# A change to a kernel

A Trainium2 kernel in raw Bass. Each change is traced through the code before it is run; then its result is given, and at the end why.

## The inputs

From the reference program:

~~~python
D_MODEL = 1024
BATCH = 1
SEQ = 2048
DEPTH = 1
DEC_BATCH = 8
DEC_SEQ = 4
PAST_LEN = 4096
PAGE_SIZE = 128
HEAD_DIM = 64
D_ATT = D_MODEL // 2
N_HEADS = D_ATT // HEAD_DIM
N_KV_HEADS = 2
IDX_HEADS = 4
IDX_DIM = 64
TOPK_MAX = 256
Q_BLOCK = 128
N_BUCKETS = 32
MAX_DISTANCE = 128
D_SSD = D_MODEL - D_ATT
SSD_HEAD_DIM = 64
SSD_HEADS = D_SSD // SSD_HEAD_DIM
SSD_GROUPS = 2
D_STATE = 64
CONV_W = 4
CONV_DIM = D_SSD + 2 * SSD_GROUPS * D_STATE
SSD_CHUNK = 128
N_EXPERT_GROUPS = 4
EXPERTS_PER_GROUP = 8
N_EXPERTS = N_EXPERT_GROUPS * EXPERTS_PER_GROUP
TOP_K_INNER = 2
D_EXPERT = D_MODEL // 2
ROW_BLOCK = 128
EPS = 1e-6
SPLIT_SIZES = (D_ATT, N_KV_HEADS * HEAD_DIM, N_KV_HEADS * HEAD_DIM, IDX_HEADS * IDX_DIM, IDX_DIM, IDX_HEADS, D_SSD, CONV_DIM, SSD_HEADS)
IN_DIM = D_ATT + 4 * N_KV_HEADS * HEAD_DIM // 2 + IDX_HEADS * IDX_DIM + IDX_DIM + IDX_HEADS + D_SSD + CONV_DIM + SSD_HEADS
kernel_name = 'hymba_dsa_ssd_hier_moe_step'
~~~

The reference program's inputs, by name, type and shape:

~~~text
x_prompt: float32 [1, 2048, 1024]
x_sample: float32 [8, 4, 1024]
cache_k: float32 [1, 320, 128, 2, 64]
cache_v: float32 [1, 320, 128, 2, 64]
cache_kidx: float32 [1, 320, 128, 64]
state_conv: float32 [1, 8, 3, 768]
state_ssm: float32 [1, 8, 8, 64, 64]
page_table: int32 [8, 32]
rel_bias: float32 [32, 8]
norm1_w: float32 [1, 1024]
w_in: float32 [1, 1024, 2380]
conv_w: float32 [1, 4, 768]
conv_b: float32 [1, 768]
dt_bias: float32 [1, 8]
a_log: float32 [1, 8]
d_skip: float32 [1, 8]
ssd_norm_w: float32 [1, 512]
w_out: float32 [1, 1024, 1024]
norm2_w: float32 [1, 1024]
w_router_group: float32 [1, 1024, 4]
b_router_group: float32 [1, 4]
w_router_expert: float32 [1, 1024, 32]
b_router_expert: float32 [1, 32]
w_gate: float32 [1, 32, 1024, 512]
w_up: float32 [1, 32, 1024, 512]
w_down: float32 [1, 32, 512, 1024]
norm_f_w: float32 [1024]
~~~

## The kernel

This version passes the check below. Parts that the changes do not touch are left out, as marked.

~~~python
from contextlib import ExitStack
import numpy as np
import concourse.bass as bass
from concourse import mybir
F32 = mybir.dt.float32
I32 = mybir.dt.int32
U32 = mybir.dt.uint32
BF16 = mybir.dt.bfloat16
ALU = mybir.AluOpType
ACT = mybir.ActivationFunctionType
AX = mybir.AxisListType
ds = bass.ds
# ... lines 13 to 15 left out
SEQ = 2048
DEC_B, DEC_T = 8, 4
DEC = DEC_B * DEC_T
# ... lines 19 to 25 left out
HEADS, KVH, IDXH = 8, 2, 4
# ... lines 27 to 32 left out
NEXP = 32
# ... lines 34 to 41 left out
GROUP = 4
# ... lines 43 to 45 left out
BITS = 31
FREE = 2
NEAR = 132
SHARE = 2
MINE = GROUP - SHARE
MASKN = GW * (NG - 1)
# ... lines 52 to 56 left out
def constants():
# ... lines 58 to 69 left out
    pad[:DEC, 3 * DEC:3 * DEC + DEC_B] = d[:, None] // DEC_T == np.arange(DEC_B)[None, :]
# ... lines 71 to 93 left out
    c["bit_f"] = np.broadcast_to(np.append(2.0 ** np.arange(BITS - 1, -1, -1), 0), (P, BITS + 1))
# ... lines 95 to 105 left out
ROWK = 8
PER = P * ROWK // PAGE
MG = NPAGE // PER
PSEG = PAST // MG
SEG = PSEG + DEC_T
def picks():
# ... lines 112 to 122 left out
    p["row_of"] = (r[:, None] // 32 == c[None, :] // 32) & (r[:, None] % DEC_T == c[None, :] % DEC_T)
    p["seq"] = r[:, None] % 32 // DEC_T == np.arange(DEC_B)[None, :]
# ... lines 125 to 131 left out
SHIFTS = np.arange(BITS - 1, -1, -1)
LATE = 24
BITROW = np.ascontiguousarray(np.broadcast_to(np.concatenate([1 << SHIFTS, [0], SHIFTS, [0]]).astype(np.int32), (P, 2 * (BITS + 1))))
class Alloc:
# ... lines 136 to 148 left out
    def sem(self, name):
        sem = self.nc.alloc_semaphore(name=f"{self.stage}_{name}")
        self.sems.append(sem)
        return sem
# ... lines 153 to 161 left out
SEARCH = ("sc", "U", "bits_i", "ub", "xb", "cand", "took", "lo16", "hi16", "cnt", "lim", "need", "low", "zero")
def search_state(a):
    t = {"sc": a.sb("sc", [P, MASKW]), "U": a.sb("U", [P, 2 * MASKN]), "bits_i": a.sb("bits_i", [P, 2 * (BITS + 1)], I32), "zero": a.sb("zero", [P, 1])}
    t.update({n: a.sb(n, [P, GROUP], I32) for n in ("ub", "xb", "cand", "took")})
    t.update({n: a.sb(n, [P, SHARE], I32) for n in ("lo16", "hi16")})
    t.update({n: a.sb(n, [P, GROUP]) for n in ("cnt", "lim", "need", "low")})
    return t
def project(nc, io, keep):
    with Alloc(nc, "pj") as a:
# ... lines 171 to 187 left out
        kid = a.sb("kid", [P, GROUP, HD])
        tap = a.sb("tap", [P, GW])
        xdec = tap[:, 0:CT * 7 * DEC_B].rearrange("p (m b j) -> p m b j", m=CT, j=7)
        dk, ctail, scst = x[:, 2, 0:CONV_DIM], x[0:3 * CT, 1, 0:P], x[0:3 * DEC_B, 3, 0:CONV_DIM]
        dprod = x[:, 1, 2 * P:2 * P + CT * DEC].rearrange("p (m b t) -> p m b t", m=CT, t=DEC_T)
        sc, U, bits_i, ub, xb, cand, took, lo16, hi16, cnt, lim, need, low, zero = (keep["se"][n] for n in SEARCH)
        rb, rb31 = a.sb("rb", [BUCKETS, HEADS]), a.sb("rb31", [BUCKETS, HEADS])
        rl = U[:, 0:IDXH * 512].rearrange("p (h n) -> p h n", h=IDXH)
        hits = [U[:, n * (MASKN // 2):(n + 1) * (MASKN // 2)].bitcast(BF16) for n in range(GROUP)]
# ... lines 197 to 212 left out
        sc_ok, cand_ok, acnt_ok, mask_ok, mask_st = (a.sem(n) for n in ("sc_ok", "cand_ok", "acnt_ok", "mask_ok", "mask_st"))
# ... lines 214 to 231 left out
        def keys(h, s):
            return GW * h + P * (s + 1)
        def row_of(h, s):
            at = sum(keys(h, j) for j in range(s))
            return sc[:, at:at + keys(h, s)]
# ... lines 237 to 245 left out
        def _(sp):
# ... lines 247 to 268 left out
            def store_masks(h):
                for s in range(GROUP):
                    sp.wait_ge(mask_ok, GROUP * h + s + 1)
                    sp.dma_start(io["mask"][GROUP * h + s][:, 0:keys(h, s)], row_of(h, s)).then_inc(mask_st, 16)
            for g in range(NG):
# ... lines 274 to 299 left out
                for s in range(GROUP):
# ... lines 301 to 305 left out
                    sp.dma_start(io["kidx_prompt"].rearrange("l b t d -> (l b t) d")[r0:r0 + P, :], kid[:, s, :]).then_inc(row_out_st[s], 16)
# ... lines 307 to 317 left out
            for b in range(DEC_B):
                sp.dma_start(io["conv_sample"][0, b], dk[3 * DEC + b * DEC_T + 1:3 * DEC + (b + 1) * DEC_T, :]).then_inc(last_out, 16)
            sp.wait_ge(last_out, 16 * (4 + DEC_B))
# ... lines 321 to 373 left out
        def _(v):
            v.memset(ssq[:], 0.0).then_inc(normed, 1)
            v.memset(cnt[:], 0.0)
# ... lines 377 to 406 left out
            def row_out(n, s, parts):
# ... lines 408 to 413 left out
                v.tensor_copy(kid[0:parts, s, :], src[0:parts, 256:320])
                v.tensor_scalar(keep["widx"][0:parts, n, :], src[0:parts, 320:324], 0.0625, None, ALU.mult)
                v.tensor_copy(keep["dtr"][0:parts, n, :], src[0:parts, 324:332]).then_inc(rw_free, 1)
            def index_scores(h, s):
                row = row_of(h, s)
# ... lines 419 to 425 left out
                        v.tensor_scalar(dst[:, P * s:wd], keep["before"], LOW, None, ALU.mult)
# ... lines 427 to 434 left out
            def count(h, tiles, op):
                for s in tiles:
                    v.tensor_scalar(hits[s][:, 0:keys(h, s)], row_of(h, s), cand[:, s:s + 1].bitcast(F32), None, op, ALU.add, accum_out=cnt[:, s:s + 1])
            def sign(h):
# ... lines 439 to 445 left out
                for s in by_vector(h):
                    v.memset(lim[:, s:s + 1], float(keys(h, s) - TOPK))
                for s in by_scalar(h):
                    v.memset(lim[:, s:s + 1], float(keys(h, s) - 2 * TOPK))
                v.drain()
                v.tensor_scalar(xb[:], cnt[:], float(TOPK), -1.0, ALU.is_lt, ALU.mult)
                v.drain()
            def steps(h, k0, k1):
                for k in range(k0, k1):
                    v.scalar_tensor_tensor(cand[:], ub[:], bits_i[:, k:k + 1], xb[:], ALU.bitwise_or, ALU.bitwise_xor)
                    v.drain().then_inc(cand_ok, 1)
                    count(h, by_vector(h), ALU.is_lt)
                    v.drain()
                    v.wait_ge(acnt_ok, BITS * h + k + 1)
                    v.tensor_tensor(took[:], cnt[:], lim[:], ALU.is_le)
                    v.drain()
                    shift = bits_i[:, BITS + 1 + k:BITS + 2 + k]
                    v.scalar_tensor_tensor(ub[:], took[:], shift, ub[:], ALU.logical_shift_left, ALU.bitwise_or)
                    v.drain()
            def masks(h):
# ... lines 466 to 471 left out
                v.tensor_scalar(took[:, mine], cnt[:, mine], float(TOPK), None, ALU.is_ge)
# ... lines 473 to 493 left out
                v.tensor_scalar(need[:], cnt[:], -1.0, float(TOPK), ALU.mult, ALU.add)
                v.drain()
                for s in range(GROUP):
                    n = keys(h, s)
                    drop_mask(v, row_of(h, s), cand[:, s:s + 1].bitcast(F32), need[:, s:s + 1], low[:, s:s + 1],
# ... lines 499 to 511 left out
            for g in range(NG):
# ... lines 513 to 521 left out
                for m in range(14):
                    if g:
                        steps(h, *steps_beside(g, m))
# ... lines 525 to 530 left out
                for s in range(GROUP):
# ... lines 532 to 536 left out
                    if g:
                        steps(h, *steps_rows(g, s))
# ... lines 539 to 544 left out
            v.tensor_copy(xdec[:, :, :, 0:3], cm[1][:, 0:CT * 3 * DEC_B].rearrange("p (m b j) -> p m b j", m=CT, j=3)).then_inc(st_copied, 1)
            last = sum(BESIDE[NG - 1]) + sum(ROWS[NG - 1])
            steps(NG - 2, last, last + 4)
# ... lines 548 to 563 left out
            each = [P, CT, DEC_B, DEC_T]
# ... lines 565 to 575 left out
            assert last + 4 == LATE
        @block.scalar
        def _(act_e):
# ... lines 579 to 581 left out
            def squares(g, subs, groups):
                for s in range(subs):
                    act_e.drain()
                    act_e.wait_ge(x_in[s], 64 * g + 64)
                    for h in range(groups):
                        part = slice(256 * h, 256 * h + 256)
                        act_e.activation(junk[:, part], x[:, s, part], ACT.Square, accum_out=ssq[:, 4 * s + h:4 * s + h + 1]).then_inc(sq, 1)
            def evac(g, m):
# ... lines 590 to 593 left out
                scale = 1.0
                if m < 4:
                    scale = HD ** -0.5
# ... lines 597 to 599 left out
                elif m == 4:
                    dst = keep["kT"][:, t0:t0 + GW]
                elif m < 7:
                    dst = qis[:, m - 5, :]
                elif m == 7:
# ... lines 605 to 610 left out
                act_e.activation(dst, src, ACT.Copy, scale=scale).then_inc(cm_free, 1)
# ... lines 612 to 628 left out
            def steps(h, k0, k1):
                for k in range(k0, k1):
                    act_e.wait_ge(cand_ok, BITS * h + k + 1)
                    for s in by_scalar(h):
                        act_e.activation(hits[s][:, 0:keys(h, s)], row_of(h, s), ACT.Sign, bias=cand[:, s:s + 1].bitcast(F32),
                                         scale=-1.0, accum_out=cnt[:, s:s + 1])
                    act_e.drain().then_inc(acnt_ok, 1)
            squares(0, GROUP, 4)
            for g in range(NG):
# ... lines 638 to 640 left out
                for m in range(14):
# ... lines 642 to 653 left out
                    if g:
                        steps(h, *steps_beside(g, m))
                silu(g, CT - 2)
                silu(g, CT - 1)
                for s in range(GROUP):
                    z_copy(g * GROUP + s, s)
                    if g:
                        steps(h, *steps_rows(g, s))
            last = sum(BESIDE[NG - 1]) + sum(ROWS[NG - 1])
            steps(NG - 2, last, last + 2)
            steps(NG - 2, last + 2, last + 4)
            n = NG * GROUP
            act_e.wait_ge(d_done, 1)
            act_e.activation(dk[0:DEC, 0:512].rearrange("p (m g d) -> p g m d", g=2, d=HD), rw[0][0:DEC, :].rearrange("p (g m d) -> p g m d", g=2, d=HD), ACT.Copy,
                             scale=HD ** -0.5).then_inc(d_copied, 1)
# ... lines 669 to 677 left out
        def _(pe):
# ... lines 679 to 695 left out
            def chunk(g, m, width_, k0=0, k1=KD):
                u = use_chunk(g, m)
                starts, cols = chan_cols(m)
                if k0 == 0:
                    pe.wait_ge(cm_free, u + 1)
                for k in range(k0, k1):
# ... lines 702 to 704 left out
                if k1 == KD:
# ... lines 706 to 768 left out
            for m in range(CT):
                mm = pe.transpose(cm[1][:, 3 * DEC_B * m:3 * DEC_B * (m + 1)], scst[:, m * P:(m + 1) * P], ident[0:3 * DEC_B, 0:3 * DEC_B])
# ... lines 771 to 792 left out
def ssd_prompt(nc, io, keep):
    with Alloc(nc, "sp") as a:
# ... lines 795 to 797 left out
        after = a.sb("after", [P, P])
# ... lines 799 to 844 left out
        def _(sp):
# ... lines 846 to 861 left out
            for c in range(NC):
                if 2 <= c < 2 + DEC_B:
# ... lines 864 to 919 left out
        def _(s):
# ... lines 921 to 942 left out
            def squares(c, b):
                for g in range(2):
# ... lines 945 to 947 left out
                    s.activation(junk[:], y[:, b, 4 * g:4 * g + 4, :], ACT.Square, accum_out=ssq[:, g:g + 1]).then_inc(sq_ok, 1)
# ... lines 949 to 964 left out
        def _(v):
# ... lines 966 to 1008 left out
            def scale(c, b):
# ... lines 1010 to 1023 left out
            def chunk(j, b, begins, ends):
# ... lines 1025 to 1043 left out
                if not ends:
                    scale(c + 1, 1 - b)
# ... lines 1046 to 1051 left out
            scale(0, 0)
# ... lines 1053 to 1112 left out
                for h in range(SSD_H):
                    if h % 4 == 0:
                        pe.wait_ge(w_ok, 2 * c + 3 + h // 4)
                    mm2 = pe.matmul(pyd[:, h * HD:(h + 1) * HD], dec[:, b, h, :], xdt[:, b, h, :], start=True, stop=True)
                mm2.then_inc(yd_ok, 1)
            segments(0)
            turn(0, 0, 0)
            with pe.Fori(0, NC // 2 - 1) as j:
                for b in range(2):
                    chunk(j, b, False)
            chunk(NC // 2 - 1, 0, False)
            chunk(NC // 2 - 1, 1, True)
            pe.wait_ge(s_new, NC + 1)
            S2 = S[:].rearrange("p (c h) d -> p c (h d)", c=2)
            pe.transpose(px[:, 0:P], S2[:, 0, :], ident).then_inc(fin_t, 1)
            pe.transpose(pb[0][:, 0:P], S2[:, 1, :], ident).then_inc(fin_t, 1)
PSEG = PAST // 4
SEG = PSEG + DEC_T
FIRST_STEPS = 3
FIRST_KEYS = 5
def search_keys(i):
    return GW * (NG - 2) + P * (i + 1)
def store_states(sp, io, keep, n):
    for b in (2 * n, 2 * n + 1):
        for c in range(2):
            sp.dma_start(io["ssm_sample"][0, b].rearrange("(g c h) p n -> c (h p) g n", g=2, c=2)[c],
                         keep["raw"][:, b, c, :].rearrange("q (g n) -> q g n", g=2)).then_inc(keep["smp_st"], 16)
def ssd_sample(nc, io, keep):
    with Alloc(nc, "sd") as a:
        R, B8, T = DEC, DEC_B, DEC_T
        ones = a.sb("ones", [R, P])
        nup = a.sb("nup", [R, R])
        dskip = a.sb("dskip", [R, SSD_H])
        normw = a.sb("normw", [R, 512])
        raw, yo = keep["raw"], keep["yo"]
        S = a.sb("S", [P, B8, 256])
        pick, idx, kid = keep["pick"], keep["idx"], keep["kid"]
        ptb = a.sb("ptb", [P, B8 * NPAGE], I32)
        ptf = a.sb("ptf", [P, B8 * MG, PER])
        pts = a.sb("pts", [P, B8 * MG])
        sc, U, bits_i, ub, xb, cand, took, lo16, hi16, cnt, lim, need, low, zero = (keep["se"][n] for n in SEARCH)
        hits = [U[:, n * (MASKN // 2):(n + 1) * (MASKN // 2)].bitcast(BF16) for n in range(GROUP)]
        cmask = a.sb("cmask", [P, B8, R])
        brow = a.sb("brow", [R, P])
        brm = a.sb("brm", [R, B8, P])
        dAb = a.sb("dAb", [R, B8, SSD_H])
        tri = a.sb("tri", [R, SSD_H, R])
        dec = a.sb("dec", [R, SSD_H, R])
        cdec = a.sb("cdec", [P, B8 * 4])
        acs, rest, wend, eacs = (a.sb(n, [R, SSD_H]) for n in ("acs", "rest", "wend", "eacs"))
        xdt, xw, xD, y = (a.sb(n, [R, SSD_H, HD]) for n in ("xdt", "xw", "xD", "y"))
        junk, ssq, ms, rstd = a.sb("junk", [R, 256]), a.sb("ssq", [R, 2]), a.sb("ms", [R, 2]), a.sb("rstd", [R, 2])
        tb = [a.ps(f"tb{n}") for n in range(4)]
        px, pb, pg, pyo = (a.ps(n) for n in ("px", "pb", "pg", "pyo"))
        par_in, prep_v, smalls, sums, rows_ok, seg_ok, s_turned, s_copied, exps, segexp, scaled, w_ok, yo_ok, yd_ok, st_ok, s_new, y_raw, sq_ok, ms_ok, pow_ok, y_ok, o_turned, o_copied, pick_in, pt_in, idx_ok, cand_ok, acnt_ok, y_half = (
            a.sem(n) for n in ("par_in", "prep_v", "smalls", "sums", "rows_ok", "seg_ok", "s_turned", "s_copied", "exps", "segexp",
                               "scaled", "w_ok", "yo_ok", "yd_ok", "st_ok", "s_new", "y_raw", "sq_ok", "ms_ok", "pow_ok", "y_ok", "o_turned",
                               "o_copied", "pick_in", "pt_in", "idx_ok", "cand_ok", "acnt_ok", "y_half"))
        block = a.block()
        def row_of(i):
            at = sum(search_keys(n) for n in range(i))
            return sc[:, at:at + search_keys(i)]
        iview = io["cache_kidx"].rearrange("l n (r k) d -> (l n r) (k d)", k=ROWK)
        cd = keep["dec"]
        upto, same, nafter, inb = cd[0:R, 0:R], cd[0:R, R:2 * R], cd[0:R, 2 * R:3 * R], cd[0:R, 3 * R:3 * R + B8]
        dt, dA = keep["dt"][0:R, TILES, :], keep["dA"][0:R, TILES, :]
        xd = keep["xactd"]
        @block.sync
        def _(sp):
            sp.dma_start(ptb[:], io["page_table"].rearrange("b n -> (b n)").unsqueeze(0).to_broadcast([P, B8 * NPAGE])).then_inc(pt_in, 16)
            sp.dma_start(pick[:], io["pick"]).then_inc(pick_in, 16)
            for t, name in ((dskip, "d_skip"), (normw, "ssd_norm_w")):
                sp.dma_start(t[:], io[name][0:1, :].to_broadcast([R, t.shape[1]])).then_inc(par_in, 16)
            for n in range(2):
                sp.wait_ge(o_copied, n + 1)
                store_states(sp, io, keep, n)
            sp.wait_ge(y_ok, 1)
            sp.dma_start(io["cat"][SEQ:TOK, 512:D], yo[:]).then_inc(keep["smp_st"], 16)
            sp.wait_ge(par_in, 32)
            sp.wait_ge(o_copied, 4)
        @block.gpsimd
        def _(pool):
# ... lines 1195 to 1200 stand in the diff
        @block.scalar
        def _(s):
            def step(k):
                s.wait_ge(cand_ok, k + 1)
                for i in range(MINE, GROUP):
                    s.activation(hits[i][:, 0:search_keys(i)], row_of(i), ACT.Sign, bias=cand[:, i:i + 1].bitcast(F32), scale=-1.0, accum_out=cnt[:, i:i + 1])
                s.drain().then_inc(acnt_ok, 1)
            s.wait_ge(smalls, 1)
            s.activation(wend[:], rest[:], ACT.Exp)
            s.activation(eacs[:], acs[:], ACT.Exp).then_inc(exps, 1)
            for g in range(2):
                gs = slice(HD * g, HD * g + HD)
                ins = s.activation(cdec[gs, :].rearrange("p (b h) -> p b h", h=4), pyo[gs, 16:80].rearrange("p (b h) -> p b h", h=SSD_H)[:, :, 4 * g:4 * g + 4], ACT.Exp)
            ins.then_inc(exps, 1)
            for n in range(4):
                s.wait_ge(s_turned, n + 1)
                s.activation(S[:, 2 * n:2 * n + 2, :], tb[n][:].rearrange("p (b q) -> p b q", q=256), ACT.Copy).then_inc(s_copied, 1)
            s.wait_ge(rows_ok, 1)
            s.activation(brow[:], pb[0:R, 0:P], ACT.Copy).then_inc(exps, 1)
            s.wait_ge(seg_ok, 1)
            s.activation(dec[:], pg[0:R, 0:256].rearrange("p (h i) -> p h i", i=R), ACT.Exp).then_inc(segexp, 1)
            step(0)
            for k in range(1, FIRST_STEPS):
                step(k)
            s.wait_ge(y_raw, 1)
            for g in range(2):
                s.drain()
                s.activation(junk[:], y[:, 4 * g:4 * g + 4, :], ACT.Square, accum_out=ssq[:, g:g + 1]).then_inc(sq_ok, 1)
# ... lines 1229 to 1232 left out
        def _(v):
            def begin(k):
                v.scalar_tensor_tensor(cand[:], ub[:], bits_i[:, LATE + k:LATE + k + 1], xb[:], ALU.bitwise_or, ALU.bitwise_xor)
                v.drain().then_inc(cand_ok, 1)
                for i in range(MINE):
                    v.tensor_scalar(hits[i][:, 0:search_keys(i)], row_of(i), cand[:, i:i + 1].bitcast(F32), None, ALU.is_lt, ALU.add, accum_out=cnt[:, i:i + 1])
                v.drain()
            def end(k):
                v.wait_ge(acnt_ok, k + 1)
                v.tensor_tensor(took[:], cnt[:], lim[:], ALU.is_le)
                v.drain()
                v.scalar_tensor_tensor(ub[:], took[:], bits_i[:, BITS + 1 + LATE + k:BITS + 2 + LATE + k], ub[:], ALU.logical_shift_left, ALU.bitwise_or)
# ... lines 1245 to 1264 left out
            v.tensor_scalar(idx[:].rearrange("p b m -> p (b m)"), pts[:], float(PAGE // ROWK), pick[:, PK["row"][0]:PK["row"][1]], ALU.mult, ALU.add).then_inc(idx_ok, 1)
# ... lines 1266 to 1357 left out
def score_sample(nc, io, keep):
    with Alloc(nc, "ss") as a:
        B, T = DEC_B, DEC_T
        pick, kid, kid_in = keep["pick"], keep["kid"], keep["kid_in"]
        qib = a.sb("qib", [P, B, 32])
        wsel = a.sb("wsel", [DEC, MG, 32])
        wrow = a.sb("wrow", [P, B])
        KI = a.sb("KI", [P, 2, MG, 512])
        sw = a.sb("sw", [P, 2, PSEG])
        shw = a.sb("shw", [P, B, P])
        swt = a.sb("swt", [P, B, T])
        x, idx = keep["xs"], keep["idx"]
        sc, U, bits_i, ub, xb, cand, took, lo16, hi16, cnt, lim, need, low, zero = (keep["se"][n] for n in SEARCH)
        hits = [U[:, n * (MASKN // 2):(n + 1) * (MASKN // 2)].bitcast(BF16) for n in range(GROUP)]
        eq, cum = U[:, 0:MASKN], U[:, MASKN:2 * MASKN]
        G2 = NG - 2
        K0 = FIRST_STEPS
        TB = [a.ps(f"TB{n}") for n in range(2)]
        SB = a.ps("SB", [P, 2, 512])
        X = a.ps("X", [P, 2, 512])
        M = a.ps("M")
        names = ("w_ok", "wp_ok", "wr_ok", "q_ok", "t_ok", "t_cp", "s_ok", "tail_ok", "r_ok", "tr_ok", "shw_ok", "sum_ok", "x_ok", "st", "cand_ok", "acnt_ok", "mask_ok", "mask_st")
        sm = {n: a.sem(n) for n in names}
        block = a.block()
        keys = search_keys
        def row_of(i):
            at = sum(keys(n) for n in range(i))
            return sc[:, at:at + keys(i)]
        iview = io["cache_kidx"].rearrange("l n (r k) d -> (l n r) (k d)", k=ROWK)
        @block.sync
        def _(sp):
            for n in range(2, 4):
                store_states(sp, io, keep, n)
            for i in range(GROUP):
                sp.wait_ge(sm["mask_ok"], i + 1)
                sp.dma_start(io["mask"][GROUP * G2 + i][:, 0:keys(i)], row_of(i)).then_inc(sm["mask_st"], 16)
            sp.wait_ge(sm["mask_st"], 16 * GROUP)
            sp.wait_ge(keep["smp_st"], 16 * (1 + 2 * DEC_B))
        @block.gpsimd
# ... lines 1397 to 1427 stand in the diff
        def _(v):
            v.memset(qib[:], 0.0)
            v.memset(wsel[:], 0.0)
            v.memset(swt[:], 0.0)
            v.drain()
            for h in range(IDXH):
                v.tensor_tensor(wsel[:, :, T * h:T * h + T], bc(keep["t_mod"][0:DEC, :].unsqueeze(1), [DEC, MG, T]),
                                bc(keep["widx"][0:DEC, TILES, h:h + 1].unsqueeze(1), [DEC, MG, T]), ALU.mult)
            v.drain().then_inc(sm["w_ok"], 1)
            for half in range(2):
                for h in range(IDXH):
                    hs = slice(HD * (h % 2), HD * (h % 2) + HD)
                    v.tensor_copy(qib[HD * half:HD * half + HD, :, T * h:T * h + T], keep["qiTd"][hs, h // 2, :].rearrange("p (b t) -> p b t", t=T))
            v.drain().then_inc(sm["q_ok"], 1)
            v.wait_ge(sm["wp_ok"], 1)
            v.tensor_copy(wrow[:], X[:, 0, 0:B])
            v.drain()
            v.wait_ge(sm["tail_ok"], 1)
            v.scalar_tensor_tensor(swt[96:P], M[96:P, 32:32 + DEC].rearrange("p (b t) -> p b t", t=T), 0.0, bc(wrow[96:P, :].unsqueeze(2), [32, B, T]), ALU.max, ALU.mult)
            v.drain().then_inc(sm["tr_ok"], 1)
            for b in range(B):
                at = PK["shift"][0] + T * (B - 1 - b)
                ins = v.tensor_scalar(shw[:, b, :], pick[:, at:at + P], wrow[:, b:b + 1], None, ALU.mult)
            ins.then_inc(sm["shw_ok"], 1)
            def count(tiles, op):
                for i in tiles:
                    v.tensor_scalar(hits[i][:, 0:keys(i)], row_of(i), cand[:, i:i + 1].bitcast(F32), None, op, ALU.add, accum_out=cnt[:, i:i + 1])
            def steps(k0, k1):
                for k in range(k0, k1):
                    v.scalar_tensor_tensor(cand[:], ub[:], bits_i[:, LATE + k:LATE + k + 1], xb[:], ALU.bitwise_or, ALU.bitwise_xor)
                    v.drain().then_inc(sm["cand_ok"], 1)
                    count(range(MINE), ALU.is_lt)
                    v.drain()
                    v.wait_ge(sm["acnt_ok"], k + 1 - K0)
                    v.tensor_tensor(took[:], cnt[:], lim[:], ALU.is_le)
                    v.drain()
                    v.scalar_tensor_tensor(ub[:], took[:], bits_i[:, BITS + 1 + LATE + k:BITS + 2 + LATE + k], ub[:], ALU.logical_shift_left, ALU.bitwise_or)
                    v.drain()
            def threshold():
                mine = slice(MINE, GROUP)
                v.tensor_tensor(cand[:], ub[:], xb[:], ALU.bitwise_xor)
                v.drain()
                count(range(MINE, GROUP), ALU.is_gt)
                v.drain()
                v.tensor_scalar(took[:, mine], cnt[:, mine], float(TOPK), None, ALU.is_ge)
# ... lines 1473 to 1486 left out
                v.tensor_tensor(cand[:, mine], ub[:, mine], xb[:, mine], ALU.bitwise_xor)
                v.drain()
                count(range(GROUP), ALU.is_gt)
                v.tensor_scalar(low[:], cand[:].bitcast(F32), 0.5 * LOW, None, ALU.max)
                v.drain()
                v.tensor_scalar(need[:], cnt[:], -1.0, float(TOPK), ALU.mult, ALU.add)
                v.drain()
            def mask(i):
                n = keys(i)
                drop_mask(v, row_of(i), cand[:, i:i + 1].bitcast(F32), need[:, i:i + 1], low[:, i:i + 1],
                          eq[:, 0:n], cum[:, 0:n], bc(zero[:], [P, n])).then_inc(sm["mask_ok"], 1)
            steps(K0, BITS - LATE)
            threshold()
            for i in range(GROUP):
                mask(i)
            v.wait_ge(sm["sum_ok"], 1)
            v.tensor_copy(x[:, 0:512], X[:, 0, :])
            v.tensor_tensor(x[:, PSEG:SEG], M[:, 64:64 + T], pick[:, PK["adm"][0]:PK["adm"][1]], ALU.add)
            v.drain()
            v.wait_ge(sm["x_ok"], 1)
        @block.tensor
        def _(pe):
            ident = keep["ident"]
            def shift(b):
                at = PK["shift"][0] + T * (B - 1 - b)
                return pick[:, at:at + P]
            def turn(b):
                pe.wait_ge(kid_in[b], 16 * MG)
                for m in range(MG):
                    if MG * b + m >= 2:
                        pe.wait_ge(sm["t_cp"], MG * b + m - 1)
                    for j in range(4):
                        mm = pe.transpose(TB[m % 2][:, j * P:(j + 1) * P], kid[:, b, m, j * P:(j + 1) * P], ident)
                    mm.then_inc(sm["t_ok"], 1)
            turn(0)
            pe.wait_ge(sm["w_ok"], 1)
            pe.matmul(X[:, 0, 0:B], wsel[:].rearrange("p m r -> p (m r)"), keep["dec"][0:DEC, 3 * DEC:3 * DEC + B], start=True, stop=True).then_inc(sm["wp_ok"], 1)
            pe.wait_ge(sm["q_ok"], 1)
            for b in range(B):
                mm = pe.matmul(M[96:P, 32 + T * b:32 + T * b + T], qib[0:HD, b, :], keep["kiT"][0:HD, SEQ + T * b:SEQ + T * b + T], start=True, stop=True)
            mm.then_inc(sm["tail_ok"], 1)
            for b in range(B):
                pe.wait_ge(sm["t_cp"], MG * b + MG)
                if b:
                    pe.wait_ge(sm["r_ok"], b)
                for m in range(MG):
                    for k in range(2):
                        mm = pe.matmul(SB[32 * m:32 * m + 32, k, :], qib[HD * k:HD * k + HD, b, :], KI[HD * k:HD * k + HD, b % 2, m, :], start=True, stop=True)
                mm.then_inc(sm["s_ok"], 1)
                if b + 1 < B:
                    turn(b + 1)
                if b == 0:
                    pe.wait_ge(sm["tr_ok"], 1)
                    pe.wait_ge(sm["shw_ok"], 1)
                    for c in range(B):
                        pe.matmul(M[:, 64:64 + T], shift(c), swt[:, c, :], start=(c == 0), stop=(c == B - 1))
                pe.wait_ge(sm["r_ok"], b + 1)
                for n in range(2):
                    mm = pe.matmul(X[:, n, :], shw[:, b, :], sw[:, b % 2, 512 * n:512 * n + 512], start=(b == 0), stop=(b == B - 1))
                if b + 1 < B:
# ... lines 1547 to 1549 left out
def search_sign(v, count, cnt, ub, xb, cand):
# ... lines 1551 to 1556 left out
    v.tensor_scalar(xb[:], cnt[:], float(TOPK), -1.0, ALU.is_lt, ALU.mult)
    v.drain()
def search_bit(v, k, count, cnt, ub, xb, cand, took, bits_i, bits_f):
# ... lines 1560 to 1563 left out
    v.tensor_scalar(took[:], cnt[:], float(TOPK), bits_f[0:ub.shape[0], ds(k, 1)], ALU.is_ge, ALU.mult)
# ... lines 1565 to 1570 left out
def search_threshold(v, count, cnt, ub, xb, cand, took, bits_i, bits_f):
    search_sign(v, count, cnt, ub, xb, cand)
    with v.Fori(0, BITS) as k:
        search_bit(v, k, count, cnt, ub, xb, cand, took, bits_i, bits_f)
# ... lines 1575 to 1586 left out
def attend_prompt(nc, io, keep):
    with Alloc(nc, "ap") as a:
        PAIRS = 4
        bias = a.sb("bias", [P, HEADS, 2 * P])
        bits_i = a.sb("bits_i", [P, 2 * (BITS + 1)], I32)
# ... lines 1592 to 1607 left out
        ub, xb, cand, took = (a.sb(n, [P, GROUP], I32) for n in ("ub", "xb", "cand", "took"))
        lo16, hi16 = a.sb("lo16", [P, SHARE], I32), a.sb("hi16", [P, SHARE], I32)
        cnt, lim, need, low = (a.sb(n, [P, GROUP]) for n in ("cnt", "lim", "need", "low"))
        marks = a.sb("marks", [P, 2, SEQ])
        hits = [marks[:, n // 2, SEQ // 2 * (n % 2):SEQ // 2 * (n % 2) + SEQ // 2].bitcast(BF16) for n in range(GROUP)]
# ... lines 1613 to 1621 left out
        cand_ok, acnt_ok, part_ok, sum_ok = (a.sem(n) for n in ("cand_ok", "acnt_ok", "part_ok", "sum_ok"))
# ... lines 1623 to 1628 left out
        def keys(s):
            return GW * H + P * (s + 1)
        def row_of(s):
            at = sum(keys(j) for j in range(s))
            return sc[:, at:at + keys(s)]
        def mask_of(i):
            return mk[:, i % 2, 0:P * (i + 1)] if i < GROUP * H else row_of(i - GROUP * H)
# ... lines 1636 to 1666 left out
        for u in range(FIRST, len(order)):
            STEP0.append(min(STEP0[-1] + (2 if FIRST < u <= FIRST + 4 else 1 if FIRST < u else 0), BITS))
        CUT = STEP0.index(BITS)
# ... lines 1670 to 1672 left out
        def _(sp):
# ... lines 1674 to 1683 left out
            for h in (0, 4, 1, 5, 2, 6, 3, 7):
                sp.dma_start(bias[:, h, :], io["skew"][h, 0:P * 383].rearrange("(q c) -> q c", c=383)[:, 127:383]).then_inc(bias_in, 16)
# ... lines 1686 to 1694 left out
        def _(pool):
            def nearest(u):
# ... lines 1697 to 1707 left out
                for e in range(2):
                    if w > near:
                        pool.tensor_copy(last[:, u % 2, e, 0:w - near], mask_of(i)[:, o:o + w - near])
                    pool.tensor_tensor(last[:, u % 2, e, w - near:w], mask_of(i)[:, o + w - near:o + w],
                                       bias[:, c + PAIRS * e, 2 * P - near:2 * P], ALU.add).then_inc(near_ok, 1)
# ... lines 1713 to 1722 left out
            def scale(i):
# ... lines 1724 to 1732 left out
            for u, (i, c) in enumerate(order):
# ... lines 1734 to 1737 left out
                if i and c == 3:
                    scale(i - 1)
# ... lines 1740 to 1743 left out
            scale(TILES - 1)
# ... lines 1745 to 1747 left out
        def _(s_):
# ... lines 1749 to 1756 left out
            def count(step):
                s_.wait_ge(cand_ok, step + 1)
                for i in range(MINE, GROUP):
                    s_.activation(hits[i][:, 0:keys(i)], row_of(i), ACT.Sign, bias=cand[:, i:i + 1].bitcast(F32),
                                  scale=-1.0, accum_out=cnt[:, i:i + 1])
                s_.drain().then_inc(acnt_ok, 1)
# ... lines 1763 to 1767 left out
            for u, (i, c) in enumerate(order):
# ... lines 1769 to 1773 left out
                for e in range(2):
# ... lines 1775 to 1778 left out
                    s_.activation(L[:, u % 2, e, 0:n], L[:, u % 2, e, 0:n], ACT.Exp, bias=nm[:, h:h + 1],
                                  accum_out=rs[:, i % 2, h:h + 1]).then_inc(exp_ok, 1)
# ... lines 1781 to 1793 left out
        def _(v):
# ... lines 1795 to 1799 left out
            for s in range(GROUP):
                v.memset(lim[:, s:s + 1], float(keys(s) - (TOPK if s < MINE else 2 * TOPK)))
            def index_scores(n):
                s, kc, w = index_block(n)
                dst = row_of(s)[:, GW * kc:GW * kc + w]
# ... lines 1805 to 1807 left out
                    v.tensor_scalar(dst[:, P * s:w], keep["before"], LOW, None, ALU.mult)
# ... lines 1809 to 1817 left out
            def count(tiles, op):
                for s in tiles:
                    v.tensor_scalar(hits[s][:, 0:keys(s)], row_of(s), cand[:, s:s + 1].bitcast(F32), None, op, ALU.add, accum_out=cnt[:, s:s + 1])
            def sign():
                count(range(GROUP), ALU.is_ge)
                v.drain()
                v.tensor_scalar(xb[:], cnt[:], float(TOPK), -1.0, ALU.is_lt, ALU.mult)
                v.drain()
            def candidate(step):
                v.scalar_tensor_tensor(cand[:], ub[:], bits_i[:, step:step + 1], xb[:], ALU.bitwise_or, ALU.bitwise_xor)
                v.drain().then_inc(cand_ok, 1)
            def settle(step):
                count(range(MINE), ALU.is_lt)
                v.drain()
                v.wait_ge(acnt_ok, step + 1)
                v.tensor_tensor(took[:], cnt[:], lim[:], ALU.is_le)
                v.drain()
                v.scalar_tensor_tensor(ub[:], took[:], bits_i[:, BITS + 1 + step:BITS + 2 + step], ub[:], ALU.logical_shift_left, ALU.bitwise_or)
                v.drain()
            def threshold():
                mine = slice(MINE, GROUP)
                v.tensor_tensor(cand[:], ub[:], xb[:], ALU.bitwise_xor)
                v.drain()
                count(range(MINE, GROUP), ALU.is_gt)
                v.drain()
                v.tensor_scalar(took[:, mine], cnt[:, mine], float(TOPK), None, ALU.is_ge)
# ... lines 1844 to 1862 left out
                v.tensor_scalar(need[:], cnt[:], -1.0, float(TOPK), ALU.mult, ALU.add)
                v.drain()
            def mask_part(s, part):
                x, n = row_of(s), keys(s)
# ... lines 1867 to 1871 left out
                elif part == 1:
                    v.scalar_tensor_tensor(eq, cum, need[:, s:s + 1], eq, ALU.is_gt, ALU.mult)
                elif part == 2:
# ... lines 1875 to 1878 left out
            def count_sampled():
                v.tensor_scalar(rl[:].rearrange("p h n -> p (h n)")[:, 0:SEG], keep["xs"][:], dcand[:].bitcast(F32), None, ALU.is_ge, ALU.add, accum_out=part[:]).then_inc(part_ok, 1)
# ... lines 1881 to 1921 left out
            for u, (i, c) in enumerate(order):
# ... lines 1923 to 1932 left out
                elif u == SAMPLED + 1:
                    sign_sampled()
                    candidate_sampled(0)
                elif u > SAMPLED + 1:
# ... lines 1937 to 1953 left out
            settle_sampled(BITS - 1)
# ... lines 1955 to 2024 left out
def attend_sample(nc, io, keep):
    with Alloc(nc, "as") as a:
        B, T = DEC_B, DEC_T
# ... lines 2028 to 2032 left out
        x, idx = keep["xs"], keep["idx"]
        pick = a.sb("pick", [P, PICK.shape[1]])
        msel = a.sb("msel", [P, B, P])
# ... lines 2036 to 2038 left out
        vnew = a.sb("vnew", [T, B, P])
        qbd = a.sb("qbd", [P, B, KVH, 4, T])
# ... lines 2041 to 2048 left out
        ost = a.sb("ost", [R, B, P])
        cand = a.sb("cand", [P, 1], I32)
# ... lines 2051 to 2057 left out
        sm = {n: a.sem(n) for n in names}
# ... lines 2059 to 2063 left out
        def _(sp):
# ... lines 2065 to 2068 left out
            for b in range(B):
                sp.dma_start(vnew[:, b, :], keep["V"][T * b:T * b + T, TILES, :]).then_inc(sm["par_in"], 16)
            for b in range(B):
# ... lines 2072 to 2079 left out
            sp.wait_ge(sm["o_ok"], B)
# ... lines 2081 to 2086 left out
        def _(pool):
            def gather(dst, view, b, sem):
                for m in range(MG):
                    pool.indirect_dma_start(dst[:, b % 2, m, :], None, view, bass.IndirectOffsetOnAxis(ap=idx[:, b, m:m + 1], axis=0)).then_inc(sem[b % 2], 16)
            for b in range(B):
# ... lines 2092 to 2102 left out
        def _(s):
# ... lines 2104 to 2107 left out
            for b in range(B):
                if b + 1 < B:
# ... lines 2110 to 2116 left out
                s.activation(L[:, 0:PSEG], SB[:].rearrange("p b n -> p (b n)"), ACT.Exp, bias=nm[:], accum_out=rs2[:, 0:1])
                s.activation(L[:, PSEG:SEG], M[:, 0:T], ACT.Exp, bias=nm[:], accum_out=rs2[:, 1:2])
                s.drain().then_inc(sm["exp_ok"], 1)
                if b + 1 < B:
# ... lines 2121 to 2128 left out
        def _(v):
# ... lines 2130 to 2133 left out
            v.tensor_scalar(cum[:], x[:], cand[:].bitcast(F32), None, ALU.is_gt, ALU.add, accum_out=part[:]).then_inc(sm["cnt_ok"], 1)
# ... lines 2135 to 2138 left out
            v.tensor_scalar(eq[:], x[:], cand[:].bitcast(F32), None, ALU.is_equal, ALU.add, accum_out=part[:]).then_inc(sm["cnt_ok"], 1)
# ... lines 2140 to 2150 left out
            v.tensor_tensor(msel[:], bc(pick[:, PK["row_of"][0]:PK["row_of"][1]].unsqueeze(1), [P, B, P]), bc(pick[:, PK["seq"][0]:PK["seq"][1]].unsqueeze(2), [P, B, P]), ALU.mult)
            v.wait_ge(sm["par_in"], 16 * (1 + T + B))
# ... lines 2153 to 2160 left out
            for b in range(B):
# ... lines 2162 to 2166 left out
                if b + 1 < B:
# ... lines 2168 to 2176 left out
                if b + 1 < B:
# ... lines 2178 to 2197 left out
        def _(pe):
# ... lines 2199 to 2238 left out
            for b in range(B):
                more = b + 1 < B
# ... lines 2241 to 2281 left out
def mix_out(nc, io, keep):
    with Alloc(nc, "mo") as a:
# ... lines 2284 to 2311 left out
        cnt, nb, incl, base, zero32 = (a.sb(n, [P, NEXP]) for n in ("cnt", "nb", "incl", "base", "zero32"))
# ... lines 2313 to 2325 left out
        sm = {n: a.sem(n) for n in names}
# ... lines 2327 to 2407 left out
        def _(s):
            def step(t, par, project, turn, route):
# ... lines 2410 to 2414 left out
                if route:
# ... lines 2416 to 2418 left out
                    s.activation(gexp[0:rows, :], lg[0:rows, 0:8], ACT.Exp, bias=ngm[0:rows, :], accum_out=gsum[0:rows, :]).then_inc(sm["gx_ok"], 1)
                    s.wait_ge(sm["d_ok"], u + 1)
                    s.activation(ex[0:rows, :], ex[0:rows, :], ACT.Exp).then_inc(sm["ex_ok"], 1)
                if project:
                    rows = rows_of(t)
                    s.wait_ge(sm["h_ok"], t + 1)
                    s.activation(junk[0:rows, :], xr[0:rows, par, :], ACT.Square, accum_out=ssq[0:rows, :]).then_inc(sm["sq_ok"], 1)
# ... lines 2426 to 2561 left out
        def _(pe):
# ... lines 2563 to 2573 left out
            def step(t, par, project, turn, route):
# ... lines 2575 to 2599 left out
                elif route:
# ... lines 2601 to 2615 left out
def experts(nc, io, keep):
    with Alloc(nc, "ex") as a:
# ... lines 2618 to 2628 left out
        pgu, ph, py = a.ps("pgu"), a.ps("ph"), a.ps("py")
        names = ("xg_in", "xt_ok", "gu_ok", "sg_ok", "hid_ok", "h_t", "h_ok", "y_ok", "y_cp", "y_st", "zero_ok", "tail_st", "go")
        sm = {n: a.sem(n) for n in names}
# ... lines 2632 to 2665 left out
        def _(pool):
            pool.memset(zero[:], 0.0).then_inc(sm["zero_ok"], 1)
            n = pool.value_load(keep["blocks"][0:1, NEXP:NEXP + 1], min_val=1, max_val=MAXBLK)
            with pool.Fori(0, n + 1) as b:
# ... lines 2670 to 2672 left out
                for hh in range(2):
                    pool.indirect_dma_start(xg[:, hh, :], None, quarters, bass.IndirectOffsetOnAxis(ap=cur[:, hh:hh + 1], axis=0)).then_inc(sm["xg_in"], 16)
# ... lines 2675 to 2768 left out
def combine(nc, io, keep):
    with Alloc(nc, "co") as a:
# ... lines 2771 to 2794 left out
        def _(pool):
            def gather(t):
                rows = rows_of(t)
                for k, dst in enumerate((ya, yb)):
                    pool.indirect_dma_start(dst[0:rows, t % NB, :], None, io["yslot"],
                                            bass.IndirectOffsetOnAxis(ap=keep["slot"][0:rows, 2 * t + k:2 * t + k + 1], axis=0)).then_inc(y_in[t % NB], 16)
# ... lines 2801 to 2811 left out
        def _(s):
# ... lines 2813 to 2817 left out
            for t in range(NT):
# ... lines 2819 to 2822 left out
                s.activation(junk[r, :], h[r, n, :], ACT.Square, accum_out=ssq[r, n:n + 1]).then_inc(sq_ok, 1)
# ... lines 2824 to 2831 left out
        def _(v):
# ... lines 2833 to 2846 left out
            def scale(t):
# ... lines 2848 to 2853 left out
            for t in range(NT):
# ... lines 2855 to 2857 left out
                if t:
                    scale(t - 1)
            scale(NT - 1)
# ... lines 2861 to 2867 left out
OUTPUTS = [("y_prompt", (1, SEQ, D)), ("y_sample", (DEC_B, DEC_T, D)),
           ("k_prompt", (1, 1, SEQ, KVH, HD)), ("v_prompt", (1, 1, SEQ, KVH, HD)), ("kidx_prompt", (1, 1, SEQ, HD)),
           ("conv_prompt", (1, 1, 3, CONV_DIM)), ("ssm_prompt", (1, 1, SSD_H, HD, STATE)),
           ("k_sample", (1, DEC_B, DEC_T, KVH, HD)), ("v_sample", (1, DEC_B, DEC_T, KVH, HD)), ("kidx_sample", (1, DEC_B, DEC_T, HD)),
           ("conv_sample", (1, DEC_B, 3, CONV_DIM)), ("ssm_sample", (1, DEC_B, SSD_H, HD, STATE))]
STEPS = {"project": project, "ssd_prompt": ssd_prompt, "ssd_sample": ssd_sample, "score_sample": score_sample, "attend_prompt": attend_prompt,
         "attend_sample": attend_sample, "mix_out": mix_out, "experts": experts, "combine": combine}
EARLY = ("project", "ssd_prompt", "ssd_sample", "score_sample", "attend_prompt")
LAST = ("combine",)
STAGES = ["project", "ssd_prompt", "ssd_sample", "score_sample", "attend_prompt", "attend_sample", "mix_out", "experts", "combine"]
def trunk_step(nc, io, stages=99):
    for name, shape in SCRATCH.items():
        if name not in io:
            io[name] = nc.dram_tensor(name, shape, F32).ap()
    io["blocks"] = nc.dram_tensor("blocks", (1, NEXP + 1), I32).ap()
    with Alloc(nc, "keep") as a:
        keep = {
            "const": a.sb("const", [P, CONST.shape[1]]),
            "kT": a.sb("kT", [P, TOK]), "kiT": a.sb("kiT", [P, TOK]), "V": a.sb("V", [P, TILES + 1, P]),
            "widx": a.sb("widx", [P, TILES + 1, IDXH]), "dtr": a.sb("dtr", [P, TILES + 1, SSD_H]),
            "xactd": a.sb("xactd", [P, CT, DEC]), "qTd": a.sb("qTd", [P, 4, DEC]), "qiTd": a.sb("qiTd", [P, 2, DEC]),
            "zd": a.sb("zd", [DEC, 512]), "dt": a.sb("dt", [P, TILES + 1, SSD_H]), "dA": a.sb("dA", [P, TILES + 1, SSD_H]),
            "gate": a.sb("gate", [P, TILES + 1, 2]), "slot": a.sb("slot", [P, 2 * (TILES + 1)], I32), "blocks": a.sb("blocks", [1, NEXP + 1], I32),
            "half": a.sb("half", [P, 32]),
        }
        keep["xs"], keep["idx"] = a.sb("xs", [P, SEG]), a.sb("idx", [P, DEC_B, MG], I32)
        keep["ub"], keep["xb"] = a.sb("ub", [P, 1], I32), a.sb("xb", [P, 1], I32)
        keep["const_in"] = a.sem("const_in")
        keep["raw_in"], keep["smp_st"] = a.sem("raw_in"), a.sem("smp_st")
        keep["kid_in"] = [a.sem(f"kid_in{b}") for b in range(DEC_B)]
        keep["const_n"] = 16
        for k, (c0, c1) in CCOL.items():
            keep[k] = keep["const"][:, c0:c1]
        with Alloc(nc, "ini") as b:
            block = b.block()
            @block.sync
            def _(sp):
                sp.dma_start(keep["const"][:], io["const"]).then_inc(keep["const_in"], 16)
                sp.wait_ge(keep["const_in"], 16)
            @block.vector
            def _(v):
                v.memset(keep["dtr"][:], 0.0)
                v.memset(keep["half"][:], -0.5)
        names = STAGES[:stages]
        early = [n for n in names if n in EARLY]
        with Alloc(nc, "se") as b:
            keep["se"] = search_state(b)
            if "project" in early:
                project(nc, io, keep)
            with Alloc(nc, "smp") as c:
                keep["raw"], keep["yo"] = c.sb("raw", [P, DEC_B, 2, P]), c.sb("yo", [DEC, 512])
                if "ssd_prompt" in early:
                    ssd_prompt(nc, io, keep)
                with Alloc(nc, "kid") as d:
                    keep["pick"] = d.sb("pick", [P, PICK.shape[1]])
                    keep["kid"] = d.sb("kid", [P, DEC_B, MG, ROWK * HD])
                    if "ssd_sample" in early:
# ... lines 2925 to 2962 left out
~~~

## The check

Each version is built for the chip and then run in the instruction-level simulator with its race detector on. The run must end, and the outputs must be finite and agree with the reference within bounds. A version can fail by a data race, a semaphore race, a deadlock, NaN or inf, wrong values, a read of memory that it has not written, or a refusal by the build. The simulator fills memory that was never written with NaN and refuses most reads of bytes that still belong to an earlier tile. The race detector takes semaphore waits and drains, with what follows from them, as order. Queue order serves between TensorE's matmuls and transposes, except in the row-tile case below; on another engine it does not order a compute instruction's write after an earlier compute instruction's read, whatever the distance. It also counts as data races, when nothing orders them, two engines on one PSUM bank and 32-partition quadrant, reads included; two matmuls from different row tiles of one tiling mode into one bank and quadrant; and two Pool instructions in which different Q7 cores both read or both write the same 16 partitions, the cores being counted from each operand's start partition. A wait on an engine's compute instruction covers its earlier compute instructions. Most reads of SBUF or PSUM bytes last written under another tensor's name are refused, padding included.

## Change 1, to the kernel above

~~~diff
--- before.py
+++ after.py
@@ -1195,6 +1195,8 @@
             pool.wait_ge(idx_ok, 1)
             for b in range(FIRST_KEYS):
                 for m in range(MG):
+                    if MG * b + m >= 2:
+                        pool.wait_ge(keep["kid_in"][(MG * b + m - 2) // MG], 16 * ((m + 2) % MG + 1))
                     pool.indirect_dma_start(kid[:, b, m, :], None, iview, bass.IndirectOffsetOnAxis(ap=idx[:, b, m:m + 1], axis=0)).then_inc(keep["kid_in"][b], 16)
             pool.wait_ge(ms_ok, 1)
             pool.tensor_tensor(rstd[:], ms[:], keep["half"][0:R, 0:2], ALU.pow).then_inc(pow_ok, 1)
@@ -1397,31 +1399,36 @@
         def _(pool):
             for b in range(FIRST_KEYS, B):
                 for m in range(MG):
+                    if MG * (b - FIRST_KEYS) + m >= 2:
+                        pool.wait_ge(kid_in[(MG * b + m - 2) // MG], 16 * ((m + 2) % MG + 1))
                     pool.indirect_dma_start(kid[:, b, m, :], None, iview, bass.IndirectOffsetOnAxis(ap=idx[:, b, m:m + 1], axis=0)).then_inc(kid_in[b], 16)
         @block.scalar
         def _(s):
-            def steps(k0, k1):
-                for k in range(k0, k1):
-                    s.wait_ge(sm["cand_ok"], k + 1 - K0)
-                    for i in range(MINE, GROUP):
-                        s.activation(hits[i][:, 0:keys(i)], row_of(i), ACT.Sign, bias=cand[:, i:i + 1].bitcast(F32), scale=-1.0, accum_out=cnt[:, i:i + 1])
-                    s.drain().then_inc(sm["acnt_ok"], 1)
-            def copies(b):
+            def counts(k):
+                s.wait_ge(sm["cand_ok"], k + 1 - K0)
+                for i in range(MINE, GROUP):
+                    s.activation(hits[i][:, 0:keys(i)], row_of(i), ACT.Sign, bias=cand[:, i:i + 1].bitcast(F32), scale=-1.0, accum_out=cnt[:, i:i + 1])
+                    if i + 1 < GROUP:
+                        yield
+                s.drain().then_inc(sm["acnt_ok"], 1)
+                yield
+            def copies(b, between):
                 for m in range(MG):
+                    if m in (2, 3):
+                        next(between, None)
                     s.wait_ge(sm["t_ok"], MG * b + m + 1)
                     if b >= 2:
                         s.wait_ge(sm["s_ok"], b - 1)
                     s.activation(KI[:, b % 2, m, :], TB[m % 2][:], ACT.Copy).then_inc(sm["t_cp"], 1)
-            copies(0)
+            copies(0, iter(()))
             for b in range(B):
+                between = counts(K0 + b) if b < BITS - LATE - K0 else iter(())
                 if b + 1 < B:
-                    copies(b + 1)
+                    copies(b + 1, between)
                 s.wait_ge(sm["s_ok"], b + 1)
                 if b >= 2:
                     s.wait_ge(sm["st"], b - 1)
                 s.activation(sw[:, b % 2, :].rearrange("p (q j k) -> p k j q", j=4, k=2), SB[:].rearrange("p k (j q) -> p k j q", j=4), ACT.Relu).then_inc(sm["r_ok"], 1)
-                if b < BITS - LATE - K0:
-                    steps(K0 + b, K0 + b + 1)
             s.wait_ge(sm["sum_ok"], 1)
             s.activation(x[:, 512:PSEG], X[:, 1, :], ACT.Copy).then_inc(sm["x_ok"], 1)
         @block.vector
~~~

### Trace

1. The diff, hunk by hunk.
 - Hunk 1, `ssd_sample` Pool: a wait on `keep["kid_in"][...]` before each gather into `kid[:, b, m, :]`, from the third gather on.
 - Hunk 2a, `score_sample` Pool: the same wait for `b` from 5 to 7, skipped for the first two gathers.
 - Hunk 2b, `score_sample` scalar: `steps` becomes the generator `counts(k)`, touching `hits[2..3]`, `cnt`, `cand_ok` and `acnt_ok`. `copies` takes it and advances it at `m` of 2 and 3. The old call after the Relu is gone.
 - No tile, shape, bank or semaphore is new.

2. Constants. `PER = P * ROWK // PAGE` = 128*8/128 = 8. The page count per sequence is 4096/128 = 32, so `MG` = 4, which agrees with `PSEG = PAST // MG` = 1024 and with `PSEG = PAST // 4`. `GROUP` = 4, `MINE` = 2, `K0` = 3, and `BITS - LATE - K0` = 4.

3. Generator count. Does each step give exactly one `acnt_ok`? For `b` = 0, `counts(3)` starts at `m` = 2. It waits for `cand_ok` >= 1, issues the `i` = 2 activation and yields because `i + 1 < GROUP` holds. At `m` = 3 it issues `i` = 3, skips the inner yield, runs `s.drain().then_inc(sm["acnt_ok"], 1)` and yields. Two `next` calls therefore finish the step. For `b` = 1, 2, 3 the steps are k = 4, 5, 6, waiting for `cand_ok` 2, 3, 4. From `b` = 4 on, `iter(())` with the default `None` does nothing. `b` = 7 makes no copies and has no step. `acnt_ok` ends at 4, matching Vector's last `k + 1 - K0` = 4.

4. Can the earlier `cand_ok` wait close a cycle?
 - At `b` = 0, Scalar stands in `copies(1)` at `m` = 2, with `t_cp` = 6 issued, waiting for `cand_ok` >= 1. Vector's first candidate follows waits on `wp_ok` and `tail_ok`.
 - The PE gives `wp_ok` after `turn(0)` and `w_ok`, and `tail_ok` after `q_ok`. From Scalar, `turn(0)` needs only `t_cp` 1 and 2, from `copies(0)`, which runs with an empty iterator. Vector gives `w_ok` and `q_ok` before any wait on Scalar.
 - At `b` = 1, Scalar needs `cand_ok` 2, which Vector gives after `acnt_ok` 1. That increment was made at `m` = 3 of the previous trip. Trips 2 and 3 repeat this.
 - PE side for the middle trip `b` = 2: the PE needs `t_cp` 12 and `r_ok` 2, both from Scalar's `b` = 1 trip, then issues the score matmuls and `turn(3)`, which Scalar's `copies(3)` reads. Vector's part of the candidate chain does not wait on the PE after `tail_ok`. No cycle appears.

5. Are the split counts still ordered in memory? `cand[:, 2:4]` is rewritten by Vector only after `acnt_ok`, and the incrementing drain follows both activations. `hits[2]` and `hits[3]` are rewritten in the next step, beyond that drain. The interposed copy writes `KI[:, b % 2, m, :]` from `TB`, which is disjoint from `hits`, `sc` and `cnt`. Reuse of `KI` waits for `s_ok` >= b-1, and the Relu into `sw[:, b % 2]` keeps its own `st` wait for b >= 2. `b` of 0 and 1 use different halves. The moved drain guarded none of these. The operands and access patterns are those of the old calls, so legality is unchanged. This hunk closes.

6. Indices of the new Pool wait. With n = 4b + m, it aims at gather n-2, whose position in its group is (m+2) % 4. Trips:
 - n=0 and n=1 have no wait.
 - n=2 waits for `kid_in[0]` >= 16*((2+2)%4+1) = 16.
 - n=3 waits for `kid_in[0]` >= 32.
 - n=4 (b=1, m=0) waits for `kid_in[0]` >= 48.
 - n=5 waits for `kid_in[0]` >= 64.
 - n=6 waits for `kid_in[1]` >= 16.
 - n=19 (b=4, m=3) waits for `kid_in[4]` >= 32.
 In `score_sample`, n=22 (b=5, m=2) waits for `kid_in[5]` >= 16, and n=31 waits for `kid_in[7]` >= 32. Every target has already been issued, so none deadlocks, even if the gathers finish out of order.

7. Which increments can meet the wait at n=2? Before it, Pool has issued
 `pool.indirect_dma_start(kid[:, 0, 0, :], ...).then_inc(keep["kid_in"][0], 16)` and the same for `kid[:, 0, 1, :]`, with nothing between them. Each raises `kid_in[0]` by 16, 32 in total. The wait asks for 16 out of a possible 32. The Trainium skill's page "DMA: Bandwidth & Descriptors" says a DMA's sixteen increments come from engines that finish independently, that completion is not FIFO, and that two DMAs in flight on one semaphore can fill each other's count. So 16 can be gather 0's share, gather 1's share, or a mixture.

8. Does something else order gathers 0 and 1? Both are on the Pool queue. The same page says nothing orders DMAs across the engines, and that one queue is no substitute for a completion wait. Between n=0 and n=1 the new condition `>= 2` is false, so no wait stands there. At n=3, `kid_in[0]` >= 32 can be met by parts of gathers 0, 1 and 2: the wait at n=2 left up to one whole gather's worth outstanding and gather 2 has joined it. At n=4 the value 48 is likewise open to gather 3. Only the n=5 kind, 64 of 64, is unambiguous. The pattern recurs for each `b`, and in the second loop from n=22.

9. Did the earlier code wait on these semaphores below the full count? The printed reader is `pe.wait_ge(kid_in[b], 16 * MG)`, 64 out of 64, which no subset can meet. The ambiguous waits are thus new. They guard no data: the next gather writes another `kid[:, b, m, :]`, and the PE still waits for all 64. Values therefore stay right and no memory race follows. The fault is in the wait itself, the case of a wait that different increments can meet.

10. Remaining place: Pool's later `pool.wait_ge(ms_ok, 1)` is now delayed by gathers that have themselves been issued. Those gathers depend only on `idx_ok` and the page data, so this only costs time.

11. Weighing. The scalar rewrite closes by step 3's two `next` calls and the drain that carries `acnt_ok`. The Pool throttle asks for 16 of `kid_in[0]` with two unordered gathers incrementing it. It is met first at n=2 in `ssd_sample`, before anything in `score_sample`. The ambiguity stands on every schedule, because no order between the two gathers exists in the program. The forecast is a semaphore race. The remaining doubt is whether the detector takes gathers of one Pool queue as ordered.

Verdict before the run: it fails with a semaphore race (chance of passing: 15 in 100).

### Result

The version failed with a semaphore race.

~~~text
SemaphoreRace: Pool (I-5733) waits for semaphore $103 keep_kid_in0 >= 16, which can be met by Pool (I-5727) (incremented it to 16) and also by Pool (I-5730) (incremented it to 32): on hardware the wait may pass after either.
~~~

## Trying a fix

Steps 7 and 8 found this: `keep_kid_in0 >= 16` on Pool can be met by I-5727 or I-5730, the first two gathers. A throttle for gather n-2 needs a semaphore that gather n-1 does not raise. Two semaphores by parity supply it, without allocating more; each gather waits for its predecessor there.

~~~diff
--- before.py
+++ after.py
@@ -1196,7 +1196,8 @@
             for b in range(FIRST_KEYS):
                 for m in range(MG):
-                    if MG * b + m >= 2:
-                        pool.wait_ge(keep["kid_in"][(MG * b + m - 2) // MG], 16 * ((m + 2) % MG + 1))
-                    pool.indirect_dma_start(kid[:, b, m, :], None, iview, bass.IndirectOffsetOnAxis(ap=idx[:, b, m:m + 1], axis=0)).then_inc(keep["kid_in"][b], 16)
+                    n = MG * b + m
+                    if n >= 2:
+                        pool.wait_ge(keep["kid_in"][n % 2], 16 * (n // 2))
+                    pool.indirect_dma_start(kid[:, b, m, :], None, iview, bass.IndirectOffsetOnAxis(ap=idx[:, b, m:m + 1], axis=0)).then_inc(keep["kid_in"][n % 2], 16)
             pool.wait_ge(ms_ok, 1)
             pool.tensor_tensor(rstd[:], ms[:], keep["half"][0:R, 0:2], ALU.pow).then_inc(pow_ok, 1)
@@ -1400,7 +1401,7 @@
             for b in range(FIRST_KEYS, B):
                 for m in range(MG):
-                    if MG * (b - FIRST_KEYS) + m >= 2:
-                        pool.wait_ge(kid_in[(MG * b + m - 2) // MG], 16 * ((m + 2) % MG + 1))
-                    pool.indirect_dma_start(kid[:, b, m, :], None, iview, bass.IndirectOffsetOnAxis(ap=idx[:, b, m:m + 1], axis=0)).then_inc(kid_in[b], 16)
+                    n = MG * b + m
+                    pool.wait_ge(kid_in[n % 2], 16 * (n // 2))
+                    pool.indirect_dma_start(kid[:, b, m, :], None, iview, bass.IndirectOffsetOnAxis(ap=idx[:, b, m:m + 1], axis=0)).then_inc(kid_in[n % 2], 16)
         @block.scalar
         def _(s):
@@ -1519,5 +1520,6 @@
                 return pick[:, at:at + P]
             def turn(b):
-                pe.wait_ge(kid_in[b], 16 * MG)
+                for p in range(2):
+                    pe.wait_ge(kid_in[p], 16 * (MG // 2) * (b + 1))
                 for m in range(MG):
                     if MG * b + m >= 2:
@@ -2902,5 +2904,5 @@
         keep["const_in"] = a.sem("const_in")
         keep["raw_in"], keep["smp_st"] = a.sem("raw_in"), a.sem("smp_st")
-        keep["kid_in"] = [a.sem(f"kid_in{b}") for b in range(DEC_B)]
+        keep["kid_in"] = [a.sem(f"kid_in{b}") for b in range(2)]
         keep["const_n"] = 16
         for k, (c0, c1) in CCOL.items():
~~~

Each semaphore has one gather in flight: n=2 asks 16, n=20 asks 160, each the sum of everything issued there. The PE asks 32 * (b + 1) of both; later increments follow the counted ones through Pool's waits, the second loop's first two gathers included. The risks are a left-out line that still indexes `kid_in` by sequence, and a fault of the scalar rewrite that the first one hid. Neither is visible in print, so a pass is likely. Chance of passing: 86 in 100.

The patched version passed the check.

The pass confirms that two alternating semaphores, raised in a fixed order, cure the race and that no left-out line needs the list of eight; it was not run on a chip. In `score_sample` the first two gathers now wait for the last two of `ssd_sample`. The scalar rewrite passed along with it but was not tested alone.

## Why change 1 failed

The rule that decides is the check's: increments that a wait may count must not stand in for one another unless an order holds between them. Its basis is in the Trainium skill's "DMA: Bandwidth & Descriptors": two DMAs in flight can fill each other's count. Before the change, the PE's full count of 64 left nothing to confuse.

On a chip the early wait guards no bytes, so only the throttle would loosen.

The trace in hindsight. Steps 6 to 8 decided it, and step 9 rightly found that the PE's full count protects the data.

Recounted for the failing version: n=3 waits for 32 with three gathers issued on that semaphore, n=4 for 48 with four, n=5 for 64 with four, and n=22 for 16 on `kid_in[5]` with two.

The result settles the doubt left in step 11 for this wait: the detector does not take the increments of these two gathers of one Pool queue as ordered. The message names only the wait in `ssd_sample`, and the patched version replaces the ambiguous waits of both loops. The generator rewrite, closed in steps 3 to 5, stands unchanged in the patched version. Step 2 rests on a page count whose defining line is left out.

To carry over. When a change adds a wait below the full count on a DMA semaphore, list every DMA that raises it. Each one that the wait does not count has to be ordered after the wait or after the increments that it counts. To throttle a stream of gathers two deep, alternate two semaphores so that each has one in flight, and keep that order across the block boundary too.
